# A change to a kernel

A Trainium2 kernel in Tile. Each change is traced through the code before it is run; then its result is given, and at the end why.

## The inputs

From the reference program:

~~~python
D_MODEL = 1024
BATCH = 1
SEQ = 256
DEPTH = 2
MEM_LEN = 256
ROPE_THETA = 500000.0
Q_BLOCK = 128
MLA_HEADS = 8
MLA_NOPE = 64
MLA_ROPE = 32
MLA_V = 64
MLA_Q_LORA = 384
MLA_KV_LORA = 256
DIFF_HEADS = 8
DIFF_D = 64
DIFF_ROT = DIFF_D // 4
MEM_HEADS = 4
MEM_HD = 128
N_BRANCH = 3
D_FF = 4 * D_MODEL
DEEPNORM_ALPHA = (2 * DEPTH) ** 0.25
DEEPNORM_BETA = (8 * DEPTH) ** -0.25
LN_EPS = 1e-5
MLA_OUT = MLA_HEADS * MLA_V
DIFF_QK = DIFF_HEADS * 2 * DIFF_D
DIFF_OUT = DIFF_HEADS * 2 * DIFF_D
MEM_OUT = MEM_HEADS * MEM_HD
BRANCH_W = MLA_OUT + DIFF_OUT + MEM_OUT
IN_SIZES = (MLA_Q_LORA, MLA_KV_LORA, MLA_ROPE, DIFF_QK, DIFF_QK, DIFF_OUT, MEM_OUT, N_BRANCH * D_MODEL)
N_IN = sum(IN_SIZES)
F32 = jnp.float32
PLE_DIM = 256
EPS = 1e-6
NEG = -1e30
TINY = 1e-30
SSD_W = D_MODEL
SSD_HEAD_DIM = 64
SSD_H = SSD_W // SSD_HEAD_DIM
SSD_G = 2
SSD_HG = SSD_H // SSD_G
SSD_N = 128
SSD_CONV = 5
SSD_XBC = SSD_W + 2 * SSD_G * SSD_N
SSD_CHUNK = 64
HG_W = D_MODEL
HG_HEAD_DIM = 128
def setup_inputs(seed=0):
    out = dict(first_inputs(seed))
    for name, value in second_inputs(seed + 1).items():
        if name != "x":
            out[name + "_2"] = value
    return out
def setup_inputs(seed=0):
    import zlib
    import numpy as np
    out = dict(_drawn_inputs(seed))
    spreads = {}
    factors = {'b_gate': 8.0,
     'mla_q_norm': 8.0,
     'mla_kv_norm': 8.0,
     'diff_subln': 5.19,
     'ssd_conv_b_2': 2.705,
     'ssd_d_2': 8.0,
     'ssd_norm_g_2': 4.259,
     'hg_lb_raw_2': 6.239,
     'hg_norm_g_2': 7.315,
     'ml_i_bias_2': 8.0,
     'ml_norm_g_2': 8.0,
     'norm_ffn_g_2': 3.172,
     'ffn_conv_b_2': 3.162,
     'final_norm_g_2': 2.755}
    for name, (base, spread) in spreads.items():
        noise = np.random.default_rng([zlib.crc32(name.encode()), seed]).standard_normal(out[name].shape)
        drawn = base * np.exp(spread * noise) if base else spread * noise
        out[name] = jnp.asarray(drawn.astype(out[name].dtype))
    for name, factor in factors.items():
        out[name] = (out[name] * factor).astype(out[name].dtype)
    return out
~~~

## The kernel

This version passes the check below. Parts that the changes do not touch are left out, as marked.

~~~python
import math
from contextlib import ExitStack
import numpy as np
import concourse.bass as bass
import concourse.tile as tile
from concourse import mybir
F32 = mybir.dt.float32
F32R = mybir.dt.float32r
BF16 = mybir.dt.bfloat16
I32 = mybir.dt.int32
AF = mybir.ActivationFunctionType
ALU = mybir.AluOpType
AX = mybir.AxisListType
PSUM = bass.MemoryType.PSUM
ADD, SUB, MUL, MAX, MIN = ALU.add, ALU.subtract, ALU.mult, ALU.max, ALU.min
P = 128
S = 256
D = 1024
DEPTH = 2
LN_EPS = 1e-5
EPS = 1e-6
TINY = 1e-30
# ... lines 23 to 30 stand in the diff
C_U = 128
C_ONE = 256
C_L = 384
C_INVM = 512
C_INVD = 528
# ... lines 36 to 43 stand in the diff
    c[:, C_ID:C_ID + P] = np.eye(P)
    c[:, C_U:C_U + P] = i[:, None] <= i[None, :]
    c[:, C_ONE:C_ONE + P] = 1.0
    c[:, C_EPS] = EPS
    c[:, C_L:C_L + P] = i[:, None] >= i[None, :]
    c[:, C_INVM:C_INVM + 16] = THETA ** (-np.arange(0, 32, 2) / 32.0)
    c[:, C_INVD:C_INVD + 8] = THETA ** (-np.arange(0, 16, 2) / 16.0)
    c[:, C_HPI] = math.pi / 2
    s, t = i[:, None] % 32, np.arange(32)[None, :]
    c[:, C_MASK:C_MASK + 32] = s == t
# ... lines 54 to 60 stand in the diff
        self.parts, self.per = parts, per
    def __getitem__(self, key):
        p, k, *rest = key
        if isinstance(k, slice):
# ... lines 65 to 67 left out
            k, part = slice(a % n, (b - 1) % n + 1), self.parts[a // n]
        else:
            k, part = k % self.per, self.parts[k // self.per]
        return part[(p, k, *rest)]
class Kern:
    def __init__(self, ctx, tc, a, out, dbg=None):
# ... lines 74 to 76 left out
        self.V, self.A, self.T, self.G = nc.vector, nc.scalar, nc.tensor, nc.gpsimd
        pool = lambda n, b, **k: ctx.enter_context(tc.tile_pool(name=n, bufs=b, **k))
        self.pc = pool("const", 1)
        self.pw = pool("wgt", 2)
        self.pb = pool("big", 1)
        self.pm = pool("mid", 2)
        self.pt = pool("tiny", 4)
# ... lines 84 to 90 stand in the diff
        self.consts()
    def nm(self, n):
        self.nid += 1
        return f"{n}_{self.nid}"
    def slot(self, shape, dt=F32):
        assert int(np.prod(shape)) <= SLOT
        t = self.pb.tile([P, SLOT], dt, tag="s4", name=self.nm("s4"), bufs=self.nslot)
        return self.shape(t, shape)
    def chan(self, nk, dt=F32):
        return Cat([self.slot((min(4, nk - k), S), dt) for k in range(0, nk, 4)], 4)
    def pair(self, nk):
        return self.chan(nk, F32R), self.chan(nk, F32R)
    def tok(self, *shape):
        return Cat([self.slot((1,) + shape) for _ in range(2)], 1)
    def shape(self, t, shape):
        n = int(np.prod(shape))
        v = t[:, :n]
        if len(shape) == 2:
            v = v.rearrange("p (a b) -> p a b", a=shape[0])
# ... lines 110 to 121 stand in the diff
        return self.shape(t, shape)
    def pmm(self, shape):
        return self.psum("mm", shape, 3)
    def ptp(self, shape):
        return self.psum("tp", shape, 3)
    def ppo(self, shape):
        return self.psum("po", shape, 2)
    def dump(self, name, src):
        if name in self.dbg:
            if isinstance(src, tuple):
                for k in (0, 4):
                    self.nc.sync.dma_start(out=self.dbg[name][:, k:k + 4], in_=src[0][:, k:k + 4].bitcast(F32))
            else:
                self.nc.sync.dma_start(out=self.dbg[name], in_=src)
    def consts(self):
        nc, V = self.nc, self.V
        c = self.pc.tile([P, C_N], F32, name="cst")
        with self.tc.high_priority(20 * AHEAD):
            nc.sync.dma_start(out=c[:, :P], in_=self.a["consts"][:, :P])
        nc.sync.dma_start(out=c[:, P:], in_=self.a["consts"][:, P:])
# ... lines 142 to 155 stand in the diff
    def unit(self, parts, kt, n):
        if self.early:
            what, hl = self.early.pop(0)
            assert what == (str(parts), kt, n)
# ... lines 160 to 162 left out
        with self.tc.high_priority(AHEAD):
            for k in range(0, kt, per):
                m = min(per, kt - k)
                raw, h, l = (self.shape(self.pw.tile([P, 1024], dt, tag=tag, name=self.nm(tag), bufs=b), (m, n))
# ... lines 167 to 172 left out
                i.append(self.A.copy(out=h, in_=raw))
                i.append(self.V.tensor_tensor(out=l, in0=raw, in1=h.bitcast(F32), op=SUB))
                hs.append(h)
                ls.append(l)
        h, l = Cat(hs, per), Cat(ls, per)
        if self.fence:
            last = self.fence.pop(0)
            for n, x in enumerate(i):
# ... lines 181 to 183 left out
    def prefetch(self, parts, kt, n):
        with self.tc.high_priority(4 * AHEAD):
            self.early.append(((str(parts), kt, n), self.unit(parts, kt, n)))
    def mm(self, **k):
        return self.T.matmul(**k)
# ... lines 189 to 191 left out
        self.tc.add_manual_dep(ins.ins, after.ins.name, NOSYNC, reason="order")
    def dense_b(self, x, w, evac):
# ... lines 194 to 199 left out
        for c0 in range(0, n, step):
            cw = min(step, n - c0)
            h, l = self.unit(parts or [w[:, c0:c0 + cw]], nk, cw)
            for j in range(0, cw, 256):
# ... lines 204 to 206 left out
                for i in range(m):
                    o = j + i * P
                    for k in range(nk):
                        for q, (wt, xt) in enumerate(((h, xh), (h, xl), (l, xh))):
                            self.mm(out=ps[:tw, i], lhsT=wt[:, k, o:o + tw], rhs=xt[:, k],
                                          start=k == 0 and q == 0, stop=k == nk - 1 and q == 2)
                evac((c0 + j) // P, m, ps)
            yield
    def dense_a(self, x, cols, evac, last=False, first=False, then=None):
        xh, xl = x
        for ci, w in enumerate(cols):
# ... lines 218 to 222 left out
            tail = 2 if (last and ci == len(cols) - 1 or first and ci == 0) and len(starts) > 1 else 1
            groups = [[k0] for k0 in starts[:-tail]] + [starts[-tail:]]
            for group in groups:
                wts = [self.unit([w[k0 * P:min(nk, k0 + ku) * P]], min(ku, nk - k0), width) for k0 in group]
                if then is not None and ci == len(cols) - 1 and group[-1] == starts[-1]:
                    then()
                for tt in range(2):
                    for k0, (h, l) in zip(group, wts):
                        for k in range(k0, min(nk, k0 + ku)):
                            for q, (xt, wt) in enumerate(((xh, h), (xl, h), (xh, l))):
                                self.mm(out=pss[tt], lhsT=xt[:, k, tt * P:(tt + 1) * P], rhs=wt[:, k - k0],
# ... lines 234 to 236 left out
                yield
# ... lines 238 to 243 left out
    def mix(self, main, side, rate, rest=True):
        due, live = 0.0, True
        for _ in main:
            due += rate
            while live and due >= 1:
                due -= 1
                live = next(side, self) is not self
        if rest:
            self.run(side)
    def pipe(self, gens):
# ... lines 254 to 256 left out
        while live or more:
# ... lines 258 to 261 left out
            yield
    def weave(self, *gens):
        live = list(gens)
        while live:
            for g in list(live):
                if next(g, self) is self:
                    live.remove(g)
                else:
                    yield
    def seq(self, *gens):
        for g in gens:
            yield from g
    def split(self, xh, xl, src, scale=None):
        if scale is None:
            return (self.A.copy(out=xh, in_=src),
                    self.V.tensor_tensor(out=xl, in0=src, in1=xh.bitcast(F32), op=SUB))
        else:
            self.A.mul(out=xh, in_=src, mul=scale)
            self.V.scalar_tensor_tensor(out=xl, in0=src, scalar=scale, in1=xh.bitcast(F32), op0=MUL, op1=SUB)
    def copy(self, out, in_):
        self.evn += 1
        if self.evn % 2:
            self.V.tensor_copy(out=out, in_=in_)
        else:
            self.A.copy(out=out, in_=in_)
    def to_ch(self, block, nk, evac, tts=(0, 1), w=P):
        for tt in tts:
            for k0 in range(0, nk, 4):
                n = min(4, nk - k0)
                ps = self.ptp((n, P))
                for k in range(n):
                    self.tr(out=ps[:w, k], in_=block(tt, k0 + k), identity=self.ident)
                evac(tt, k0, n, ps[:w])
    def rsqrt(self, out, x, scale, eps, add=None):
        V = self.V
        n = x.shape[1]
        v, y, t = self.tiny((n,)), self.tiny((n,)), self.tiny((n,))
        V.tensor_scalar(out=v, in0=x, scalar1=-0.5 * scale, scalar2=-0.5 * eps if add is None else add, op0=MUL, op1=ADD)
        i = self.tiny((n,), I32)
        V.tensor_scalar(out=i, in0=v.bitcast(I32), scalar1=0x7FFFFFFF, scalar2=1, op0=ALU.bitwise_and,
                        op1=ALU.arith_shift_right)
        V.tensor_scalar(out=y.bitcast(I32), in0=i, scalar1=-1, scalar2=0x5F3759DF - 0x400000, op0=MUL, op1=ADD)
# ... lines 304 to 309 left out
                V.tensor_tensor(out=t, in0=y, in1=y, op=MUL)
                V.tensor_tensor(out=t, in0=t, in1=v, op=MUL)
                V.scalar_tensor_tensor(out=o, in0=t, scalar=1.5, in1=y, op0=ADD, op1=MUL)
    def params(self, vecs, tag):
        rows = sum(int(np.prod(v.shape)) // P for v in vecs)
        assert rows <= P
        r = self.pc.tile([P, P], F32, tag="prow", name=self.nm("prow"), bufs=2)
        o, offs = 0, []
        for v in vecs:
            n = int(np.prod(v.shape)) // P
            self.nc.sync.dma_start(out=r[o:o + n], in_=v.rearrange("(n p) -> n p", p=P))
            offs.append((o, n))
            o += n
        ps = self.ptp((P,))
        self.tr(out=ps[:, :rows], in_=r[:rows], identity=self.ident[:rows, :rows])
        c = self.pc.tile([P, P], F32, tag="pcol" + tag, name=self.nm("pcol"), bufs=2)
        self.V.tensor_copy(out=c[:, :rows], in_=ps[:, :rows])
        return [c[:, o:o + n] for o, n in offs]
    def row_bc(self, vec):
        t = self.slot((D,))
        self.nc.sync.dma_start(out=t, in_=vec.rearrange("(o n) -> o n", o=1).broadcast_to([P, D]))
        return t
    def rope_tables(self):
        nc, V, A = self.nc, self.V, self.A
        n = 24
        pi = self.tiny((2,), I32)
        nc.sync.dma_start(out=pi, in_=self.a["positions"].rearrange("b (t p) -> p (b t)", p=P), allow_slow_non_contiguous=True)
        pf = self.tiny((2,))
        V.tensor_copy(out=pf, in_=pi)
        ang, k, r = (self.s2((2, n)) for _ in range(3))
        for tt in range(2):
            V.tensor_scalar(out=ang[:, tt], in0=self.c[:, C_INVM:C_INVM + n], scalar1=pf[:, tt:tt + 1], scalar2=None, op0=MUL)
        mg = 1.5 * 2.0 ** 23
        V.tensor_scalar(out=k, in0=ang, scalar1=1.0 / (2 * math.pi), scalar2=mg, op0=MUL, op1=ADD)
        V.tensor_scalar(out=k, in0=k, scalar1=mg, scalar2=None, op0=SUB)
        c1, c2 = 6.28125, 0.0019350051879882812
        c3 = 2 * math.pi - c1 - c2
        for q, cc in enumerate((c1, c2, c3)):
            V.scalar_tensor_tensor(out=r, in0=k, scalar=-cc, in1=ang if q == 0 else r, op0=MUL, op1=ADD)
        lim = 3.1415925
        V.tensor_scalar(out=r, in0=r, scalar1=lim, scalar2=-lim, op0=MIN, op1=MAX)
        sn, cs = self.s2((2, n)), self.s2((2, n))
        A.activation(out=sn, in_=r, func=AF.Sin)
        A.activation(out=r, in_=r, func=AF.Abs)
        A.activation(out=cs, in_=r, func=AF.Sin, scale=-1.0, bias=self.c[:, C_HPI:C_HPI + 1])
        self.rope = {}
        for half, o in ((16, 0), (8, 16)):
            t = self.pc.tile([P, 2, 2, 2, half], F32, name=f"rope{half}")
# ... lines 358 to 361 left out
    def rotate(self, x, tt, half):
        V = self.V
# ... lines 364 to 368 left out
        V.tensor_tensor(out=tf, in0=xr, in1=c.rearrange("p a b -> p (a b)").unsqueeze(1).to_broadcast([P, g, 2 * half]), op=MUL)
        for i in range(2):
            V.tensor_tensor(out=u[:, :, i], in0=x[:, :, (1 - i) * half:(2 - i) * half],
                            in1=s[:, i].unsqueeze(1).to_broadcast([P, g, half]), op=MUL)
        V.tensor_tensor(out=xr, in0=tf, in1=u.rearrange("p g a b -> p g (a b)"), op=ADD)
    def exps(self, sc, scale):
        m = sc.shape[1]
        mx, sm, r = self.tiny((m,)), self.tiny((m,)), self.tiny((m,))
        self.V.reduce_max(out=mx, in_=sc, axis=AX.X)
        self.V.tensor_scalar(out=mx, in0=mx, scalar1=-scale, scalar2=None, op0=MUL)
        e = self.s2((m, S))
        for i in range(m):
            self.A.activation(out=e[:, i], in_=sc[:, i], func=AF.Exp, bias=mx[:, i:i + 1], scale=scale,
                              accum_out=sm[:, i:i + 1])
        self.V.reciprocal(out=r, in_=sm)
        return e, r
    def pt_of(self, e):
        ps = self.ptp((2, S))
        for qt in range(2):
            for kt in range(2):
                self.tr(out=ps[:, kt, qt * P:(qt + 1) * P], in_=e[:, qt, kt * P:(kt + 1) * P], identity=self.ident)
        pT = self.s2((2, S))
        self.copy(pT, ps)
        return pT
    def scores(self, *pairs):
        scs = [self.ptp((2, S)) for _ in pairs]
        for qt in range(2):
            for sc, (q, k) in zip(scs, pairs):
                self.mm(out=sc[:, qt], lhsT=q[:, qt * P:(qt + 1) * P], rhs=k, start=True, stop=True)
        return scs
    def values(self, po, pT, v):
        for qt in range(2):
            for kt in range(2):
                self.mm(out=po[qt], lhsT=pT[:, kt, qt * P:(qt + 1) * P], rhs=v[kt], start=kt == 0, stop=kt == 1)
    def mem_kv(self, l):
        w = self.a["mem_w_kv"][l]
        kT = self.slot((4, S))
        v = self.slot((2, 512))
# ... lines 407 to 409 left out
    def load_ch(self, src, nk=8):
        t = self.tok(nk * P)
        for tt in range(2):
# ... lines 413 to 437 left out
        V, A = self.V, self.A
# ... lines 439 to 450 left out
        for tt in range(2):
# ... lines 452 to 455 left out
        V = self.V
        mv, rs = self.tiny((2,)), self.tiny((1,))
        V.bn_aggr(out=mv, in_=st[tt])
# ... lines 459 to 463 left out
    def first_layer(self, l, x, xT, last, filler):
        nc, V, A, T, a = self.nc, self.V, self.A, self.T, self.a
# ... lines 466 to 470 left out
        V.tensor_scalar(out=bg, in0=bg, scalar1=0.5, scalar2=None, op0=MUL)
        V.tensor_scalar(out=sub, in0=sub, scalar1=1.0 - lam0, scalar2=None, op0=MUL)
# ... lines 473 to 478 left out
        A.activation(out=lr, in_=lr, func=AF.Exp)
        nlam = self.pc.tile([P, 1], F32, tag="nlam", name=self.nm("nlam"), bufs=2)
        V.tensor_tensor(out=nlam, in0=lr[:, 1:2], in1=lr[:, 0:1], op=SUB)
        V.tensor_scalar(out=nlam, in0=nlam, scalar1=-lam0, scalar2=None, op0=ADD)
# ... lines 483 to 516 left out
        c0, cols = 640, []
# ... lines 518 to 535 left out
        for tt in range(2):
# ... lines 537 to 545 left out
        def plain(heads, q, k, v, width, scale, out):
            po = [self.ppo((heads, width)) for _ in range(2)]
# ... lines 548 to 560 left out
        def diff():
            po = [None]
# ... lines 563 to 580 left out
        def diff_norm():
            for qt in range(2):
                ms, rd = self.tiny((8,)), self.tiny((8,))
# ... lines 584 to 636 left out
        rows = [self.row_bc(a[n][l]) for n in ("ln1_g", "ln1_b")]
# ... lines 638 to 667 left out
        rows = [self.row_bc(a[n][l]) for n in ("ln2_g", "ln2_b")]
        x2 = self.tok(D)
        if last:
            ms = self.s2((2, 2), tag="ms", bufs=2)
            def rest(tt):
                self.last_norm(r2, st, x2, rows, ms, tt)
# ... lines 674 to 676 left out
        self.layernorm(r2, st, x2, x2T, (g2, b2), rows)
        for tt in range(2):
# ... lines 679 to 681 left out
        V = self.V
# ... lines 683 to 690 left out
    def rms_ch(self, h, ms, g, rest=None, split=True):
        V, A = self.V, self.A
        uT = self.pair(8)
        ends = []
        with self.tc.high_priority(3 * AHEAD):
            hn = self.tok(D) if g is not None else h
            evac = self.affine(uT, g, None, ends) if g is not None else self.splitter(uT, ends)
            block = lambda tt, k: hn[:, tt, k * P:(k + 1) * P]
            for tt in range(2):
                if rest is not None:
                    rest(tt)
                if g is not None:
                    c0, rs = self.tiny((1,)), self.tiny((1,))
                    V.tensor_scalar(out=c0, in0=ms[:, tt, 0:1], scalar1=-0.5 / D, scalar2=-0.5 * EPS, op0=MUL, op1=ADD)
                    self.rsqrt(rs, ms[:, tt, 1:2], 1.0 / D, None, c0)
                    for c in (slice(0, 512), slice(512, D)):
# ... lines 707 to 714 left out
        self.A.activation(out=self.s2((512,)), in_=h[:, tt, ci * 512:(ci + 1) * 512], func=AF.Square,
                          accum_out=ms[:, tt, ci:ci + 1])
    def conv(self, y, ps, taps, bias):
        V, A = self.V, self.A
# ... lines 719 to 721 left out
        for i in range(m):
            A.activation(out=y[:, i], in_=ps[:, i], func=AF.Identity, scale=w[i][c], bias=bias(i))
# ... lines 724 to 732 left out
    def silu2(self, out, x, t=None):
        if t is None:
            t = self.s2(x.shape[1:])
        self.A.activation(out=t, in_=x, func=AF.Tanh, scale=0.5)
        self.V.scalar_tensor_tensor(out=out, in0=t, scalar=1.0, in1=x, op0=ADD, op1=MUL)
    def rows(self, src, add=None):
        T = self.T
        ps = self.ptp((S,))
        for d, w, tri, t0 in ((0, self.UW, self.U, 0), (32, self.LW, self.L, 1)):
            o = ps[d:d + 32]
            t1 = 1 - t0
            self.mm(out=o, lhsT=src[:, t0, d:d + 32], rhs=w, start=True, stop=False)
            if add is not None:
                for t in range(2):
                    self.mm(out=o[:, t * P:(t + 1) * P], lhsT=add[:, t, d:d + 32], rhs=self.ident, start=False, stop=False)
            self.mm(out=o[:, t1 * P:(t1 + 1) * P], lhsT=src[:, t1, d:d + 32], rhs=tri, start=False, stop=True)
        r = self.s2((S,), tag="rows", bufs=2)
        self.V.tensor_copy(out=r[:64], in_=ps[:64])
        return r
    def rows_tok(self, r):
# ... lines 753 to 782 stand in the diff
        flat = lambda v: v.rearrange("a b -> (a b)")
        nmix, cw, cbias, sng, hng, mng, nffn = self.params(
            [a["norm_mix_g_2"][l], flat(a["ssd_conv_w_2"][l]), a["ssd_conv_b_2"][l], a["ssd_norm_g_2"][l],
             a["hg_norm_g_2"][l], a["ml_norm_g_2"][l], a["norm_ffn_g_2"][l]], "a")
        fw = a["ffn_conv_w_2"][l]
        cols = [fw[0], fw[1]] + ([flat(a["hg_lb_raw_2"][i]) for i in range(DEPTH)] if l else [])
        f0, f1, *lbr = self.params(cols, "b")
        f2, fb = self.params([fw[2], a["ffn_conv_b_2"][l]], "c")
        sb = self.pc.tile([P, 96], F32, tag="sbias", name=self.nm("sbias"), bufs=2)
        for o, v in ((0, flat(a["ssd_dt_bias_2"][l])), (32, flat(a["ml_f_bias_2"][l])), (48, flat(a["ml_i_bias_2"][l])),
                     (64, flat(a["ssd_a_log_2"][l]))):
            n = v.shape[0]
            nc.sync.dma_start(out=sb[:, o:o + n], in_=v.rearrange("(o n) -> o n", o=1).broadcast_to([P, n]))
        dsk = self.pc.tile([P, 8], F32, tag="dsk", name=self.nm("dsk"), bufs=2)
        dv_ = a["ssd_d_2"][l].rearrange("(k two) -> two k", two=2)
        for i in range(2):
            nc.sync.dma_start(out=dsk[i * 64:(i + 1) * 64], in_=dv_[i:i + 1].broadcast_to([64, 8]), allow_slow_non_contiguous=True)
        V.tensor_scalar(out=dsk, in0=dsk, scalar1=0.5, scalar2=None, op0=MUL)
        for g_, c_ in ((sng, 0.5), (hng, 0.25), (mng, 0.5)):
            V.tensor_scalar(out=g_, in0=g_, scalar1=c_, scalar2=None, op0=MUL)
        if l:
            lb = self.pc.tile([P, 4, 16], F32, tag="lb", name=self.nm("lb"), bufs=2)
            mx, e0, e1 = (self.tiny((16,)) for _ in range(3))
            V.tensor_tensor(out=mx, in0=lbr[0], in1=lbr[1], op=MAX)
            for e_, r_ in ((e0, lbr[0]), (e1, lbr[1])):
                V.tensor_tensor(out=e_, in0=r_, in1=mx, op=SUB)
                A.activation(out=e_, in_=e_, func=AF.Exp)
# ... lines 810 to 814 left out
            V.tensor_tensor(out=lb[:, 0], in0=e1, in1=e0, op=SUB)
# ... lines 816 to 819 left out
    def second_layer(self, l, h, ms, rest):
        nc, V, A, a = self.nc, self.V, self.A, self.a
# ... lines 822 to 824 left out
        bc = lambda v: v.unsqueeze(1).to_broadcast([P, 2, v.shape[1]])
        def hg_cols(hg):
            o = 512 * hg
            q, fr, v = self.slot((4, S)), [self.slot((4, S)) for _ in range(2)], self.slot((2, 512))
            def gen():
                yield from self.dense_a(uT, [w[:, 5664 + o:5664 + o + 512]], lambda ci, tt, ps: A.copy(out=v[:, tt], in_=ps), first=hg == 0)
                for d in range(2):
                    c = 3616 + d * D + o
# ... lines 833 to 838 stand in the diff
        self.run(self.dense_b(uT, [w[:, 10784:10816], w[:, 2560:2592]], lambda j, m, ps: self.copy(smT[:64], ps[:64, 0])))
        ps = self.ptp((2, 64))
        for tt in range(2):
            self.tr(out=ps[:, tt], in_=smT[:64, tt * P:(tt + 1) * P], identity=self.ident[:64, :64])
        sm = self.s2((2, 64), tag="sm", bufs=1)
        V.tensor_copy(out=sm, in_=ps)
        y, t0, t1, t2 = (self.s2((2, 48)) for _ in range(4))
        V.tensor_tensor(out=y[:, :, :32], in0=sm[:, :, 32:], in1=bc(sb[:, :32]), op=ADD)
        V.scalar_tensor_tensor(out=y[:, :, 32:], in0=sm[:, :, 16:32], scalar=-1.0, in1=bc(sb[:, 32:48]), op0=MUL, op1=SUB)
        A.activation(out=t0, in_=y, func=AF.Abs)
        A.activation(out=t0, in_=t0, func=AF.Exp, scale=-1.0)
        V.tensor_scalar(out=t1, in0=t0, scalar1=2.0, scalar2=None, op0=ADD)
        V.reciprocal(out=t1, in_=t1)
        V.tensor_tensor(out=t0, in0=t0, in1=t1, op=MUL)
        V.tensor_tensor(out=t1, in0=t0, in1=t0, op=MUL)
        V.tensor_scalar(out=t2, in0=t1, scalar1=1.0 / 15, scalar2=None, op0=MUL)
        for n in (13, 11, 9, 7, 5, 3):
            V.scalar_tensor_tensor(out=t2, in0=t2, scalar=1.0 / n, in1=t1, op0=ADD, op1=MUL)
        V.scalar_tensor_tensor(out=t2, in0=t2, scalar=1.0, in1=t0, op0=ADD, op1=MUL)
        V.tensor_scalar(out=y, in0=y, scalar1=0.0, scalar2=None, op0=MAX)
        V.scalar_tensor_tensor(out=y, in0=t2, scalar=2.0, in1=y, op0=MUL, op1=ADD)
        dt = self.s2((2, 32), tag="dt", bufs=1)
        V.tensor_copy(out=dt, in_=y[:, :, :32])
        ea = self.tiny((32,))
        A.activation(out=ea, in_=sb[:, 64:96], func=AF.Exp)
        pa, sf, ig = (self.s2((2, 2, 32), tag="pad", bufs=3) for _ in range(3))
        for t in (pa, sf, ig):
            V.memset(t, 0.0)
        for tt in range(2):
            dir2 = lambda v: v.rearrange("p (d n) -> p d n", d=2)
            V.tensor_tensor(out=pa[:, tt, :, :16], in0=dir2(dt[:, tt]), in1=dir2(ea), op=MUL)
# ... lines 870 to 872 left out
        pa, sf, ig = cat(pa), cat(sf), cat(ig)
        xs, bcm = self.chan(8), self.slot((4, S))
        def ev_x(j, m, ps):
            y = self.s2((m, S))
            self.conv(y, ps, lambda i: [cw[:, 12 * t + j + i:12 * t + j + i + 1] for t in range(5)],
                      lambda i: cbias[:, j + i:j + i + 1])
# ... lines 879 to 888 stand in the diff
                for s in range(2):
                    self.mm(out=ps[:, s], lhsT=bcm[:, g, s * P:(s + 1) * P], rhs=bcm[:, 2 + g], start=True, stop=True)
                c = self.slot((2, 384))
                A.mul(out=c[:, :, :S], in_=ps, mul=0.125)
                for s in range(2):
                    A.copy(out=c[:, s, S:], in_=c[:, s, s * P:(s + 1) * P])
                cb.append(c)
            yield
            def inputs(g):
                t = [self.slot((2, 8, 64)) for _ in range(2)]
                xd.append(t)
                for tt in range(2):
                    ps = self.ptp((4, P))
                    for k in range(4):
                        self.tr(out=ps[:, k], in_=xs[:, 4 * g + k, tt * P:(tt + 1) * P], identity=self.ident)
                    for d in range(2):
                        q = dt[:, tt, d * 16 + 8 * g:d * 16 + 8 * (g + 1)].unsqueeze(2).to_broadcast([P, 8, 64])
# ... lines 906 to 914 stand in the diff
                po = self.ppo((S,))
                first, last, every = slice(0, P), slice(P, S), slice(0, S)
# ... lines 917 to 923 stand in the diff
            for hp in range(8):
                if hp % 4 == 0:
                    yield from inputs(hp // 4)
                es = [weights(2 * hp)]
                yield
                if done:
                    outputs(*done.pop())
                es.append(weights(2 * hp + 1))
                yield
                done.append((hp, es))
            outputs(*done.pop())
            yield
# ... lines 936 to 939 left out
        def ssd_norm(out):
            ps = self.ptp((2, S))
            for g in range(2):
                for k in range(4):
                    sq = self.s2((S,))
                    A.activation(out=sq, in_=yT[:, 4 * g + k], func=AF.Square)
                    self.mm(out=ps[:, g], lhsT=self.ones, rhs=sq, start=k == 0, stop=k == 3)
            rb = self.s2((2, S))
            A.activation(out=rb, in_=ps, func=AF.Sqrt, scale=0.25 / 512, bias=self.c[:, C_EPS:C_EPS + 1])
            V.reciprocal(out=rb, in_=rb)
            for g in range(2):
                V.tensor_tensor(out=yT[:, 4 * g:4 * g + 4], in0=yT[:, 4 * g:4 * g + 4],
                                in1=rb[:, g:g + 1].to_broadcast([P, 4, S]), op=MUL)
                for k in range(4 * g, 4 * g + 4):
                    A.activation(out=out[0][:, k], in_=yT[:, k], func=AF.Copy, scale=sng[:, k:k + 1])
                    V.scalar_tensor_tensor(out=out[1][:, k], in0=yT[:, k], scalar=sng[:, k:k + 1],
                                           in1=out[0][:, k].bitcast(F32), op0=MUL, op1=SUB)
        def gate(b, gt):
            return self.dense_b(uT, w[:, 11840 + b * D:11840 + (b + 1) * D],
                                lambda j, m, ps: A.activation(out=gt[:, j:j + m], in_=ps, func=AF.Tanh, scale=0.5))
        def branch(b, gt, x, wb):
            yield from self.dense_b(x, wb, self.merge(merged, gt, b == 0))
        def hg_gate(hg):
            o = 512 * hg
            gg = self.slot((4, S))
            def ev_gg(j, m, ps):
                t = self.s2((m, S))
                self.silu2(t, ps)
                for i in range(m):
                    c = 4 * hg + j + i
                    A.activation(out=gg[:, j + i], in_=t[:, i], func=AF.Copy, scale=hng[:, c:c + 1])
            return gg, self.dense_b(uT, w[:, 6688 + o:6688 + o + 512], ev_gg)
# ... lines 972 to 978 stand in the diff
                yield from self.dense_b(uT, w[:, 8736 + o:8736 + o + 512],
                                        lambda j, m, ps: A.mul(out=k[:, j:j + m], in_=ps, mul=128 ** -0.5))
                yield from self.dense_a(uT, [w[:, 9760 + o:9760 + o + 512]],
                                        lambda ci, tt, ps: self.copy(va[:, tt, :, :P], ps.rearrange("p (a b) -> p a b", b=P)))
            return (q, k, va), gen()
        def ml_gate(hg):
            o = 512 * hg
            mo = self.slot((4, S))
            def ev_o(j, m, ps):
                t = self.s2((m, S))
                A.activation(out=t, in_=ps, func=AF.Tanh, scale=0.5)
                for i in range(m):
                    c = 4 * hg + j + i
                    A.activation(out=mo[:, j + i], in_=t[:, i], func=AF.Identity, scale=mng[:, c:c + 1], bias=mng[:, c:c + 1])
            return mo, self.dense_b(uT, w[:, 10816 + o:10816 + o + 512], ev_o)
        def ml_rows():
            ra = self.rows(sf, ig)
            rm = self.s2((S,), tag="rows", bufs=2)
            V.tensor_tensor_scan(out=rm[:32], data0=ra[:32], data1=ra[:32], initial=-3.0e38, op0=MAX, op1=MAX)
            V.tensor_copy(out=rm[32:64], in_=ra[32:64])
            for n in range(8):
# ... lines 1000 to 1013 stand in the diff
                hd = 4 * hg + i
# ... lines 1015 to 1032 stand in the diff
                    V.reciprocal(out=den, in_=den)
                    o = hs[:, tt, i]
                    A.activation(out=o, in_=ps[:, 0, :P], func=AF.Copy, scale=den[:, 0:1])
                    V.scalar_tensor_tensor(out=o, in0=ps[:, 1, :P], scalar=den[:, 1:2], in1=o, op0=MUL, op1=ADD,
                                           accum_out=sums[:, 0, tt, i:i + 1])
            yield from self.pipe([head(i) for i in range(4)])
            out = out()
            V.tensor_scalar(out=sums[:, 0], in0=sums[:, 0], scalar1=-1.0 / P, scalar2=None, op0=MUL)
            for tt in range(2):
                junk = self.s2((P,))
                for i in range(4):
                    A.activation(out=junk, in_=hs[:, tt, i], func=AF.Square, bias=sums[:, 0, tt, i:i + 1],
                                 accum_out=sums[:, 1, tt, i:i + 1])
                rs = self.tiny((4,))
# ... lines 1047 to 1050 left out
                ps = self.ptp((4, P))
                for i in range(4):
                    self.tr(out=ps[:, i], in_=hs[:, tt, i], identity=self.ident)
                self.gated(out, mo)(tt, 0, 4, ps)
            yield
# ... lines 1056 to 1064 stand in the diff
            def new():
                parts.append(self.pair(4))
                return parts[-1]
            return new
        whole = lambda parts: tuple(Cat([q.parts[0] for q in z], 4) for z in zip(*parts))
        side = mlstm(0, rows, *m0, mo0, half(ym))
        self.mix(self.dense_b(uT, w[:, :1024], ev_z), side, MIX[1], False)
# ... lines 1072 to 1074 left out
        self.mix(self.seq(gate(0, gt), branch(0, gt, ysT, a["w_br_ssd_2"][l])), side, MIX[1])
        h1, h1d = hg_cols(1)
        gg1, gg1d = hg_gate(1)
        self.mix(self.seq(h1d, gg1d), self.hgrn(l, 0, *h0, gg0, half(yh), lb), MIX[2])
# ... lines 1079 to 1081 left out
        self.mix(self.seq(m1d, mo1d, gate(1, gt)), self.hgrn(l, 1, *h1, gg1, half(yh), lb), MIX[3])
        yhT = whole(yh)
        self.dump(f"yh{l}", yhT)
        gt2 = self.chan(8)
        self.mix(self.seq(branch(1, gt, yhT, a["w_br_hg_2"][l]), gate(2, gt2)), mlstm(1, rows, *m1, mo1, half(ym)), MIX[4])
# ... lines 1087 to 1092 stand in the diff
        def add(h, ms):
            def ev(ci, tt, ps):
                o = h[:, tt, ci * 512:(ci + 1) * 512]
                V.tensor_tensor(out=o, in0=o, in1=ps, op=ADD)
# ... lines 1097 to 1099 left out
        pt = self.s2((2, 256))
        for tt in range(2):
            nc.sync.dma_start(out=pt[:, tt], in_=a["p_2"][l, 0, tt * P:(tt + 1) * P])
        pT = self.s2((2, S), F32R), self.s2((2, S), F32R)
        self.to_ch(lambda tt, k: pt[:, tt, k * P:(k + 1) * P], 2, self.splitter(pT))
        ms = self.s2((2, 2), tag="ms", bufs=2)
        self.run(self.dense_a(mT, self.chunks(a["w_out_2"][l]), add(h, ms), True))
        for tt in range(2):
            self.dump(f"mix{l}_{tt}", h[:, tt])
        pp = self.tok(D)
# ... lines 1110 to 1115 left out
        for j in range(0, F, 2):
# ... lines 1117 to 1119 left out
            for o in (0, F):
# ... lines 1121 to 1124 left out
                ys.append(y)
# ... lines 1126 to 1131 left out
        def ev_p(ci, tt, ps):
            t = self.s2((512,))
            c = slice(ci * 512, (ci + 1) * 512)
            A.activation(out=t, in_=ps, func=AF.Tanh, scale=0.5)
# ... lines 1136 to 1138 left out
        ms = self.s2((2, 2), tag="ms", bufs=2)
        self.run(self.dense_a(hT, self.chunks(a["w_ple_gate_2"][l]), ev_p, True, True,
                              then=(lambda: self.first_unit(l + 1)) if l < DEPTH - 1 else None))
        for tt in range(2):
# ... lines 1143 to 1152 left out
    def hgrn(self, l, hg, q, f, v, gg, yT, lb):
        V, A, T = self.V, self.A, self.T
        k, Q = [self.slot((4, S)) for _ in range(2)], [self.slot((4, S)), q]
        for d in range(2):
            A.activation(out=k[d], in_=f[d], func=AF.Sigmoid, scale=-1.0)
        for d in range(2):
            A.activation(out=f[d], in_=f[d], func=AF.Tanh, scale=0.5)
# ... lines 1160 to 1170 left out
        yield
# ... lines 1172 to 1177 left out
        def prod(o, lh, rh):
            self.mm(out=o, lhsT=lh, rhs=rh, start=True, stop=True)
        mask = lambda m: m.unsqueeze(1).to_broadcast([P, 8, 32])
        flat = lambda t: t.rearrange("p a b c -> p (a b) c")
        ps = self.ptp((4, 2, 32))
        blocks(ps, lambda o, i, c, b: prod(o, ks[i // 2][:, i % 2, c:c + 32], q[:, i, c:c + 32]), 32)
        V.tensor_tensor(out=flat(ac), in0=flat(ps), in1=mask(self.masks[0]), op=MUL)
# ... lines 1185 to 1188 left out
        for n in range(8):
            L = 1 << n
# ... lines 1191 to 1240 left out
        for tt in range(2):
            po = self.ppo((4, P))
# ... lines 1243 to 1258 left out
        V = self.V
        g = self.row_bc(self.a["final_norm_g_2"])
        for tt in range(2):
# ... lines 1262 to 1283 left out
        for tt in range(2):
# ... lines 1285 to 1291 left out
        for tt in range(2):
# ... lines 1293 to 1323 left out
~~~

## The check

Each version is built for the chip and then run in the instruction-level simulator with its race detector on. The run must end, and the outputs must be finite and agree with the reference within bounds. A version can fail by a data race, a semaphore race, a deadlock, NaN or inf, wrong values, a read of memory that it has not written, or a refusal by the build. The simulator fills memory that was never written with NaN and refuses most reads of bytes that still belong to an earlier tile. Tile gives a tile its slot at its first write; tiles of one tag take their slots in the order in which the code first writes them, while other ready work may be reordered; a deadlock over slots is found when the kernel is built.

## Change 1, to the kernel above

~~~diff
--- before.py
+++ after.py
@@ -23,8 +23,9 @@
 ALPHA = (2 * DEPTH) ** 0.25
 THETA = 500000.0
 BIG = 1e30
-SLOT = 1040
+SLOT = 1032
 AHEAD = 100
+DEC = 4
 MIX = (1.5, 0.5, 1.1, 1.2, 1.3)
 NOSYNC = mybir.DependencyInfo(mybir.DependencyClass.NoSync, mybir.DependencyReason.DATA)
 C_ID = 0
@@ -36,8 +37,7 @@
 C_HPI = 536
 C_EPS = 537
 C_MASK = 538
-C_E = C_MASK + 6 * 32
-C_N = C_E + 64
+C_N = C_MASK + 6 * 32
 def const_array():
     c = np.zeros((P, C_N), np.float32)
     i = np.arange(P)
@@ -54,7 +54,6 @@
     for n, w in enumerate((1, 2, 4, 8, 16)):
         m = (s // (2 * w) == t // (2 * w)) & (s // w != t // w)
         c[:, C_MASK + 32 * (n + 1):C_MASK + 32 * (n + 2)] = m
-    c[:, C_E:C_E + 64] = (i[:, None] % 64) == np.arange(64)[None, :]
     return c
 class Cat:
     def __init__(self, parts, per):
@@ -84,7 +83,9 @@
         self.nslot = 24
         self.fence = []
         self.early = []
+        self.spare, self.turn = True, 0
         self.par = {}
+        self.pd = pool("rowd", 1, space=bass.MemoryType.DRAM)
         self.ps = pool("ps", 4, space=PSUM)
         self.evn = 0
         self.nid = 0
@@ -110,12 +111,16 @@
         elif len(shape) == 3:
             v = v.rearrange("p (a b c) -> p a b c", a=shape[0], b=shape[1])
         return v
-    def s2(self, shape, dt=F32, bufs=10, tag="s2"):
+    def s2(self, shape, dt=F32, bufs=7, tag="s2"):
+        if tag == "s2" and self.spare:
+            self.turn += 1
+            if self.turn * DEC // 12 != (self.turn - 1) * DEC // 12:
+                return self.shape(self.pm.tile([P, 768], dt, tag="dec", name=self.nm(tag), bufs=DEC), shape)
         n = 512 if tag == "s2" else int(np.prod(shape))
         t = self.pm.tile([P, n], dt, tag=tag, name=self.nm(tag), bufs=bufs)
         return self.shape(t, shape)
     def tiny(self, shape, dt=F32):
-        t = self.pt.tile([P, 32], dt, tag="tiny", name=self.nm("tiny"), bufs=40)
+        t = self.pt.tile([P, 32], dt, tag="tiny", name=self.nm("tiny"), bufs=32)
         return self.shape(t, shape)
     def psum(self, tag, shape, bufs):
         t = self.ps.tile([P, 512], F32, tag=tag, name=self.nm(tag), bufs=bufs)
@@ -142,14 +147,9 @@
         self.c = c
         self.ident = c[:, C_ID:C_ID + P]
         self.U, self.L = c[:, C_U:C_U + P], c[:, C_L:C_L + P]
-        self.E = self.pc.tile([P, 64], F32R, name="E")
-        V.tensor_copy(out=self.E, in_=c[:, C_E:C_E + 64])
-        self.identb = self.pc.tile([P, P], BF16, name="identb")
-        V.tensor_copy(out=self.identb, in_=self.ident)
-        self.inv_u = self.pc.tile([P, P], BF16, name="inv_u")
-        V.tensor_scalar(out=self.inv_u, in0=self.U, scalar1=-BIG, scalar2=BIG, op0=MUL, op1=ADD)
-        self.inv_l = self.pc.tile([P, P], BF16, name="inv_l")
-        V.tensor_scalar(out=self.inv_l, in0=self.L, scalar1=-BIG, scalar2=BIG, op0=MUL, op1=ADD)
+        self.bar = self.pc.tile([P, 3, P], BF16, name="bar")
+        for n, tri in enumerate((self.U, self.L, self.U)):
+            self.G.tensor_scalar(out=self.bar[:, n], in0=tri, scalar1=-BIG, scalar2=BIG, op0=MUL, op1=ADD)
         self.ones = c[:, C_ONE:C_ONE + P]
         self.UW, self.LW = c[:, C_U:C_U + S], c[:, C_ONE:C_ONE + S]
         self.masks = [c[:, C_MASK + 32 * n:C_MASK + 32 * (n + 1)] for n in range(6)]
@@ -753,30 +753,26 @@
         ps = self.ptp((2, 64))
         for tt in range(2):
             self.tr(out=ps[:, tt], in_=r[:64, tt * P:(tt + 1) * P], identity=self.ident[:64, :64])
-        t = self.s2((2, 64), tag="rtok", bufs=3)
+        t = self.s2((2, 64), tag="rtok", bufs=4)
         self.V.tensor_copy(out=t, in_=ps)
         return t
-    def rows_hl(self, r):
-        R = self.s2((S,), F32R, tag="R", bufs=1)
-        self.A.copy(out=R[:64], in_=r[:64])
-        self.V.tensor_tensor(out=R[64:], in0=r[:64], in1=R[:64].bitcast(F32), op=SUB)
-        return R
-    def decay(self, R, h, tok):
-        out = []
-        for s in range(2):
-            ps = self.ptp((384,))
-            full, part = ((h, self.inv_u), (32 + h, self.inv_l))
-            if s:
-                full, part = part, full
-            cols = slice(s * P, (s + 1) * P)
-            for o, (r, inv), tok_cols, diag in ((ps[:, :S], full, slice(0, S), cols), (ps[:, S:], part, cols, slice(0, P))):
-                self.mm(out=o, lhsT=self.E[:, r:r + 1].to_broadcast([P, P]), rhs=R[:, tok_cols], start=True, stop=False)
-                self.mm(out=o[:, diag], lhsT=self.identb, rhs=inv, start=False, stop=True)
-            e = self.s2((384,))
-            for o, r in ((slice(0, S), full[0]), (slice(S, 384), part[0])):
-                self.A.activation(out=e[:, o], in_=ps[:, o], func=AF.Exp, scale=-1.0, bias=tok[:, s, r:r + 1])
-            out.append(e)
-        return out
+    def rows_out(self, r, heads, tag):
+        d = self.pd.tile([heads, 2, 384], F32, tag=tag, name=self.nm(tag), bufs=2)
+        f, b = r[:heads], r[32:32 + heads]
+        for s, c, src in ((0, slice(0, S), f), (0, slice(S, 384), b[:, :P]), (1, slice(0, S), b), (1, slice(S, 384), f[:, P:])):
+            self.nc.gpsimd.dma_start(out=d[:, s, c], in_=src)
+        return d
+    def decay(self, rd, h, tok):
+        e = self.s2((2, 384), tag="dec", bufs=DEC)
+        with self.tc.high_priority(AHEAD):
+            self.nc.gpsimd.dma_start(out=e, in_=rd[h:h + 1].broadcast_to([P, 2, 384]))
+            b = e.rearrange("p s (n t) -> p s n t", t=P)
+            self.G.tensor_tensor(out=b[:, 0, 0:3:2], in0=b[:, 0, 0:3:2], in1=self.bar[:, 0:2], op=ADD)
+            self.G.tensor_tensor(out=b[:, 1, 1:3], in0=b[:, 1, 1:3], in1=self.bar[:, 1:3], op=ADD)
+        for s, r in ((0, (h, 32 + h)), (1, (32 + h, h))):
+            for o, q in ((slice(0, S), r[0]), (slice(S, 384), r[1])):
+                self.A.activation(out=e[:, s, o], in_=e[:, s, o], func=AF.Exp, scale=-1.0, bias=tok[:, s, q:q + 1])
+        return e
     def second_params(self, l):
         nc, V, A, a = self.nc, self.V, self.A, self.a
         lb = None
@@ -833,6 +829,7 @@
                     yield from self.dense_b(uT, w[:, c:c + 512], lambda j, m, ps: A.copy(out=fr[d][:, j:j + m], in_=ps))
                 yield from self.dense_b(uT, w[:, 2592 + o:2592 + o + 512], lambda j, m, ps: self.silu2(q[:, j:j + m], ps))
             return (q, fr, v), gen()
+        self.spare = False
         h0, h0d = hg_cols(0)
         next(h0d)
         smT = self.s2((S,), tag="rows", bufs=2)
@@ -879,10 +876,12 @@
             self.silu2(xs[:, j:j + m] if j < 8 else bcm[:, j - 8:j - 8 + m], y)
         xbc = self.dense_b(uT, w[:, 1024:2560], ev_x)
         yT = xs
+        def ssd_rows():
+            r = self.rows(pa)
+            srows.extend((self.rows_tok(r), self.rows_out(r, 16, "rds")))
+            yield
         def ssd():
-            r = self.rows(pa)
-            tok = self.rows_tok(r)
-            R = self.rows_hl(r)
+            tok, rd = srows
             cb, xd = [], []
             for g in range(2):
                 ps = self.ptp((2, S))
@@ -906,9 +905,8 @@
                         V.tensor_tensor(out=t[d][:, tt], in0=ps.rearrange("p n (a b) -> p (n a) b", b=64), in1=q, op=MUL)
                 yield
             def weights(hd):
-                e = self.decay(R, hd, tok)
-                for s in range(2):
-                    V.tensor_tensor(out=e[s], in0=e[s], in1=cb[hd // 8][:, s], op=MUL)
+                e = self.decay(rd, hd, tok)
+                V.tensor_tensor(out=e, in0=e, in1=cb[hd // 8], op=MUL)
                 return e
             def outputs(hp, es):
                 xf, xb = xd[hp // 4]
@@ -917,7 +915,7 @@
                 for n, (x, s, o, e) in enumerate(((xf, 0, every, every), (xb, 0, first, slice(S, 384)),
                                                   (xf, 1, last, slice(S, 384)), (xb, 1, every, every))):
                     for i in range(2):
-                        self.mm(out=po[64 * i:64 * i + 64, o], lhsT=x[:, s, 2 * hp % 8 + i], rhs=es[i][s][:, e],
+                        self.mm(out=po[64 * i:64 * i + 64, o], lhsT=x[:, s, 2 * hp % 8 + i], rhs=es[i][:, s, e],
                                 start=n == 0, stop=n == 3)
                 V.scalar_tensor_tensor(out=yT[:, hp], in0=xs[:, hp], scalar=dsk[:, hp:hp + 1], in1=po, op0=MUL, op1=ADD)
             done = []
@@ -972,7 +970,7 @@
         def ml_cols(hg):
             o = 512 * hg
             q, k = self.slot((4, S)), self.slot((4, S))
-            va = self.slot((2, 4, 130))
+            va = self.slot((2, 4, 129))
             V.memset(va[:, :, :, 128:129], 1.0)
             def gen():
                 yield from self.dense_b(uT, w[:, 7712 + o:7712 + o + 512], lambda j, m, ps: self.copy(q[:, j:j + m], ps))
@@ -1000,14 +998,15 @@
                 d = 1 << n
                 V.tensor_tensor(out=rm[32:64, :S - d], in0=rm[32:64, :S - d], in1=rm[32:64, d:], op=MAX)
             atok, mtok = self.rows_tok(ra), self.rows_tok(rm)
-            R = self.rows_hl(rm)
-            em = self.s2((2, 64), tag="rtok", bufs=3)
+            rd = self.rows_out(rm, 8, "rdm")
+            em = self.s2((2, 64), tag="rtok", bufs=4)
             V.tensor_tensor(out=em, in0=atok, in1=ig, op=SUB)
             V.tensor_tensor(out=em, in0=em, in1=mtok, op=SUB)
             A.activation(out=em, in_=em, func=AF.Exp)
-            return R, atok, em.rearrange("p t (d n) -> p t d n", d=2)
+            rows.extend((rd, atok, em.rearrange("p t (d n) -> p t d n", d=2)))
+            yield
         def mlstm(hg, rows, q, k, va, mo, out):
-            R, atok, em = rows
+            rd, atok, em = rows
             hs = self.slot((2, 4, P))
             sums = self.s2((2, 2, 4), tag="sums", bufs=2)
             def head(i):
@@ -1015,18 +1014,18 @@
                 sp = self.ptp((2, S))
                 for s in range(2):
                     self.mm(out=sp[:, s], lhsT=k[:, i, s * P:(s + 1) * P], rhs=q[:, i], start=True, stop=True)
-                e = self.decay(R, hd, atok)
+                e = self.decay(rd, hd, atok)
+                V.tensor_tensor(out=e[:, :, :S], in0=e[:, :, :S], in1=sp, op=MUL)
                 for s in range(2):
-                    V.tensor_tensor(out=e[s][:, :S], in0=e[s][:, :S], in1=sp[:, s], op=MUL)
-                    V.tensor_tensor(out=e[s][:, S:], in0=e[s][:, S:], in1=sp[:, s, s * P:(s + 1) * P], op=MUL)
+                    V.tensor_tensor(out=e[:, s, S:], in0=e[:, s, S:], in1=sp[:, s, s * P:(s + 1) * P], op=MUL)
                 yield
                 for tt in range(2):
                     ps = self.ppo((2, 129))
-                    f = [(e[0][:, tt * P:(tt + 1) * P], 0)] + ([(e[1][:, S:], 1)] if tt else [])
-                    b = [(e[1][:, tt * P:(tt + 1) * P], 1)] + ([] if tt else [(e[0][:, S:], 0)])
+                    f = [(e[:, 0, tt * P:(tt + 1) * P], 0)] + ([(e[:, 1, S:], 1)] if tt else [])
+                    b = [(e[:, 1, tt * P:(tt + 1) * P], 1)] + ([] if tt else [(e[:, 0, S:], 0)])
                     for d, ops in enumerate((f, b)):
                         for n, (lh, s) in enumerate(ops):
-                            self.mm(out=ps[:, d], lhsT=lh, rhs=va[:, s, i, :129], start=n == 0, stop=n == len(ops) - 1)
+                            self.mm(out=ps[:, d], lhsT=lh, rhs=va[:, s, i], start=n == 0, stop=n == len(ops) - 1)
                     den = self.tiny((2,))
                     A.activation(out=den, in_=ps[:, :, 128], func=AF.Abs)
                     V.tensor_tensor(out=den, in0=den, in1=em[:, tt, :, hd], op=MAX)
@@ -1056,9 +1055,9 @@
         m0, m0d = ml_cols(0)
         gg0, gg0d = hg_gate(0)
         mo0, mo0d = ml_gate(0)
-        self.mix(xbc, h0d, 1, False)
-        self.mix(self.seq(h0d, m0d, mo0d, gg0d), ssd(), MIX[0])
-        rows = ml_rows()
+        srows, rows = [], []
+        self.mix(xbc, self.seq(ssd_rows(), h0d), 1, False)
+        self.mix(self.seq(h0d, ml_rows(), m0d, mo0d, gg0d), ssd(), MIX[0])
         ysT = self.pair(8)
         ym, yh = [], []
         def half(parts):
@@ -1087,6 +1086,7 @@
         ymT = whole(ym)
         self.dump(f"ym{l}", ymT)
         self.run(branch(2, gt2, ymT, a["w_br_ml_2"][l]))
+        self.spare = True
         mT = self.pair(8)
         for k in range(0, 8, 2):
             self.split(mT[0][:, k:k + 2], mT[1][:, k:k + 2], merged[:, k:k + 2], 0.5)
~~~

### Trace

1. The diff in order.
 - `SLOT` 1040→1032, `DEC = 4`; `C_E` and its 64 columns go.
 - `spare`, `turn`, and a DRAM pool `pd`.
 - `s2`: 10→7 buffers; while `spare`, some calls take tag `dec` ([P,768], 4 buffers). `tiny` 40→32.
 - `E`, `identb`, `inv_u`, `inv_l` are replaced by `bar` [P,3,P] BF16, written by GpSimd.
 - `rtok` 3→4. `rows_hl` is replaced by `rows_out` (DRAM tiles `rds`, `rdm`). `decay` loads a broadcast row, adds `bar`, takes Exp.
 - `spare = False` before `hg_cols(0)`, `True` after the last branch.
 - `ssd_rows` is new; `ssd`, `weights`, `outputs`, `mlstm` index one `e` tile. `va` becomes (2,4,129).
 - `ml_rows` becomes a generator. The mixes become `self.mix(xbc, self.seq(ssd_rows(), h0d), 1, False)` and `self.mix(self.seq(h0d, ml_rows(), m0d, mo0d, gg0d), ssd(), MIX[0])`.

2. Slot size. 2·4·129 = 1032, so `assert int(np.prod(shape)) <= SLOT` holds for `va`. The memset covers column 128 and the evacuation covers `:P`; `va[:, s, i]` is 129 columns, all written. The other printed slots need at most 1024 elements. This closes for the printed lines.

3. Space per partition. Added: `dec` 4·768·4 = 12288, `rtok` 512, `bar` 768, together 13568. Removed: three `s2` 6144, `R` 1024, eight `tiny` 1024, the four old constants 256+256+256+256 = 1024, constant columns 256, slots 24·8·4 = 768, together 10240. Growth is 3328 bytes. The weight pool's buffer counts are in left-out lines, so no total can be formed.

4. Is the new layout of a decay row equal to the old one? Old s=0: row h over 256 columns with `inv_u` on 0:128, then row 32+h columns 0:128 with `inv_l`. New: `f` to 0:S, `b[:, :P]` to S:384; blocks 0 and 2 (`0:3:2`) get `bar[:, 0:2]` = (U, L). Old s=1: row 32+h with `inv_l` on 128:256, then row h columns 128:256 with `inv_u`. New: `b`, then `f[:, P:]`; blocks 1 and 2 get `bar[:, 1:3]` = (L, U). The biases use `(h, 32+h)` and `(32+h, h)` as before. -BIG·1+BIG is 0 and the rest stays about 1e30, so Exp gives 0. Values agree.

5. Are the operands legal? `bar`, `c` and `e` are in SBUF, so GpSimd touches no PSUM. The DMA moves SBUF to DRAM and back with equal F32 types; the Trainium skill's DMA page says a source may repeat, so the zero-step source is allowed. In `mlstm`, `e[:, :, :S]` times `sp` has one PSUM input on VectorE. The same page says two DMAs are not ordered without a completion wait; `d` is a tile from `pd`, so its write and read are tracked accesses and get semaphores. Closed.

6. Can the `dec` tag run out? In `ssd`, hp=0 makes heads 0 and 1. At hp=1, head 2 makes three live tiles; `outputs` then reads 0 and 1; head 3 follows. Head 4 takes the first tile's slot, whose readers are already in the code. At hp=7 the peak is again three. With `spare` on, turns 3, 6, 9, 12 go to `dec`: reusing a `dec` slot takes 12 calls and an eighth `s2` tile at least 11 calls after the first, no tighter than the old ten. With `spare` off, the printed bursts of `s2` are small (`y, t0, t1, t2` is four against seven). Closed for printed code.

7. `rtok`: `tok` stays alive through `ssd` while `ml_rows` makes `atok`, `mtok`, `em`: four tiles, four buffers. `rows`: `smT`, then `r`, then `ra` and `rm`; the readers of `smT` and `r` stand before `ra` and `rm` in the code. Closed.

8. Are `srows` and `rows` filled before use? The first yield of `xbc` makes `mix` call `next(side, self)`, which runs `ssd_rows` to its yield, so `tok, rd = srows` later unpacks two items. `ml_rows` sits in the main sequence of the second mix, which is run to its end before `mlstm` starts. That question closes.

9. What becomes of `h0d`, now inside a temporary `seq`? `seq` does `for g in gens: yield from g`. In the first mix `rest` is False, so `mix` returns with the side suspended. Earlier the side was `h0d` itself, held by a local name. Now the only reference to the `seq` generator is the argument. When `mix` returns, Python closes it, and closing a generator suspended in `yield from g` closes `g`. If that `g` is `h0d`, it is finished for good although the name remains.

10. Does `seq` reach `h0d`? `xbc` covers 2560−1024 = 1536 columns. A weight tile holds 1024 elements shaped (m, n), so one unit is at most 1024 columns wide and `xbc` yields N ≥ 2 times. At rate 1 the side is advanced N times: the first runs `ssd_rows`, the second enters `h0d`. So it is suspended in `h0d` unless `h0d` ends first.

11. Can `h0d` end by then? With `next(h0d)` it has had 1+(N−1) = N advances. Its work is `dense_a` (at least one yield) and three `dense_b` of 512 columns, which yield together at least as often as 1536 columns do. The total exceeds N. With a step of 512, N = 3, and three advances reach only the early yields against at least four. The exact step is in left-out lines, but for any step the end of the `q` projection is outstanding. `h0d` is closed unfinished.

12. Consequence. The second mix's `self.seq(h0d, ml_rows(), ...)` gets nothing from a closed generator and goes straight to `ml_rows`. No exception arises. The outstanding writes `A.copy(out=fr[d][:, j:j + m], in_=ps)` and `self.silu2(q[:, j:j + m], ps)` are never issued; with a 512 step both `fr` tiles and `q` lack their writes wholly.

13. Who reads them? `self.hgrn(l, 0, *h0, gg0, half(yh), lb)` begins with `A.activation(out=k[d], in_=f[d], func=AF.Sigmoid, scale=-1.0)`, and later a matmul takes `rhs=q[:, i, c:c + 32]`. No other printed line writes h0's `q` before that. This reads bytes that no instruction wrote for these tiles: never-written memory or an earlier slot tile's data.

14. The remaining named side, `side = mlstm(0, ...)`, is held by a local across its `False` mix, so it survives. Only `h0d` is lost.

15. Weighing. Layout, operands, DRAM ordering and tag counts close; space cannot be totalled but grew by only 3328 bytes. The closing of `h0d` happens while the program is traced, on every schedule, and leaves `hgrn` for the first half with inputs never written. The expected failure is a refused read of unwritten or stale tile memory; NaN from the fill would be the later form of the same fault.

Verdict before the run: it reads memory that it has not written, or goes out of bounds (chance of passing: 4 in 100).

### Result

The version read memory that it had not written, or went out of bounds.

~~~text
RuntimeError: Attempt to read data for sbuf tensor s4_2050_11153 (id: 1708) accessed memory that's potentially conflicting with
  - s4_1767_9396 (line 98, 
~~~

## Trying a fix

Step 9 found it. The message, cut after "(line 98,", names s4_2050_11153 against s4_1767_9396, whose line 98 is the tile call in `slot`; step 13's unwritten h0 slots likely match. The repair tried here keeps the `seq` around `h0d` referenced and resumes it.

~~~diff
--- before.py
+++ after.py
@@ -1057,6 +1057,7 @@
         mo0, mo0d = ml_gate(0)
         srows, rows = [], []
-        self.mix(xbc, self.seq(ssd_rows(), h0d), 1, False)
-        self.mix(self.seq(h0d, ml_rows(), m0d, mo0d, gg0d), ssd(), MIX[0])
+        lead = self.seq(ssd_rows(), h0d)
+        self.mix(xbc, lead, 1, False)
+        self.mix(self.seq(lead, ml_rows(), m0d, mo0d, gg0d), ssd(), MIX[0])
         ysT = self.pair(8)
         ym, yh = [], []
~~~

The local `lead` keeps the suspended generator open, and the second mix runs it to its end, so both `fr` tiles and `q` are written before `hgrn`. Tile sizes and buffer counts stay the same. The returned projections take more `s2`, PSUM and weight tiles beside `ssd`, so a slot deadlock or a fault in the new DMA rows, hidden so far, could show. The traced counts closed, so passing is the likelier outcome. Chance of passing: 82 in 100.

The patched version passed the check.

The pass confirms that holding the wrapper in `lead` and resuming it closes the fault; the patched version was not run on a chip. The patch cures: the missing projections are issued again. It keeps every part of the change and adds no ordering of its own. The other printed driver call that returns early has its side in the local `side`, so no second place needs mending. The forecast's feared slot deadlock did not appear.

## Why change 1 failed

The deciding rule is Python's, applied to this code: a suspended generator that nothing references is closed, and closing it inside `yield from g` closes `g` too. Before the change the side was `h0d` itself, which its local name kept open across the early return of `mix`.

A chip would be harmed: the writes are absent from the program, and `hgrn` would compute on stale bytes (not run).

The trace in hindsight. The verdict before the run was right. Step 9 decided it, and steps 10 to 13 carried it to the read in `hgrn`. Step 6 is false in one number: "an eighth `s2` tile at least 11 calls after the first". With calls 3, 6, 9 and 12 diverted, `s2` calls 1, 2, 4, 5, 7, 8, 10, 11 put the eighth 10 calls after the first, which still equals the old ten buffers. Step 12 says that with a 512 step both `fr` tiles lack their writes wholly; the printed lines give that only for `q`, since a `v` projection with one yield would let three advances write both `fr` tiles. Step 11 named three advances only for a 512 step, which is in left-out lines, but its conclusion holds for any step; step 6 closed only printed bursts. Step 3 could form no space total. The patched version passed with the DRAM rows, `bar`, the slot size of 1032 and the buffer counts of `s2`, `dec`, `tiny` and `rtok` unchanged, which settles those doubts, the space included, for the build and the simulator only.

To carry over. When a change wraps a named generator in a temporary one and hands it to a driver that may return early, check who still holds the wrapper; if nobody does and the wrapper was suspended inside the inner generator, that generator is closed and its remaining instructions are never issued.
